# A change to a kernel

A Trainium2 kernel in Tile. Each change is traced through the code before it is run; then its result is given, and at the end why.

## The inputs

From the reference program:

~~~python
D_MODEL = 1024
BATCH = 1
SEQ = 1024
DEPTH = 1
HEAD_DIM = 64
N_META = 16
BLOCK = 128
NEG_INF = -1e30
SWA_WINDOW = 128
SWA_Q_HEADS = 8
SWA_KV_HEADS = 2
SWA_GROUP = SWA_Q_HEADS // SWA_KV_HEADS
FOX_HEADS = 8
LRU_WIDTH = D_MODEL // 2
LRU_BLOCKS = 8
LRU_BLOCK_DIM = LRU_WIDTH // LRU_BLOCKS
CONV_WIDTH = 4
LRU_C = 8.0
REL_BUCKETS = 32
REL_MAX_DIST = 128
D_FF = ((-(-8 * D_MODEL // 3)) + 255) // 256 * 256
N_BRANCH = 3
SPLIT_SIZES = (
    SWA_Q_HEADS * HEAD_DIM,
    SWA_KV_HEADS * HEAD_DIM,
    SWA_KV_HEADS * HEAD_DIM,
    FOX_HEADS * HEAD_DIM,
    FOX_HEADS * HEAD_DIM,
    FOX_HEADS * HEAD_DIM,
    FOX_HEADS,
    LRU_WIDTH,
    LRU_WIDTH,
    N_BRANCH * D_MODEL,
)
IN_COLS = sum(SPLIT_SIZES)
kernel_name = "hybrid_swa_fox_rglru_block"
_drawn_inputs = setup_inputs
def setup_inputs(seed: int = 0) -> dict:
    key = jax.random.key(seed)
    ks = jax.random.split(key, 24)
    f32 = jnp.float32
    nrm = lambda k, shape, scale: jax.random.normal(k, shape, f32) * scale
    u = jax.random.uniform(ks[10], (DEPTH, LRU_WIDTH), f32, 0.9, 0.999)
    a0 = u ** (1.0 / LRU_C)
    return {
        "x": nrm(ks[0], (BATCH, SEQ, D_MODEL), 1.0),
        "meta_tokens": nrm(ks[1], (N_META, D_MODEL), 1.0),
        "rel_bias_table": nrm(ks[2], (REL_BUCKETS, SWA_Q_HEADS), 0.5),
        "norm_mix": 1.0 + nrm(ks[3], (DEPTH, D_MODEL), 0.02),
        "w_in": nrm(ks[4], (DEPTH, D_MODEL, IN_COLS), D_MODEL ** -0.5),
        "swa_sinks": nrm(ks[5], (DEPTH, SWA_Q_HEADS), 0.5),
        "fox_forget_bias": 2.0 + 3.0 * jax.random.uniform(ks[6], (DEPTH, FOX_HEADS), f32),
        "conv_w": nrm(ks[7], (DEPTH, CONV_WIDTH, LRU_WIDTH), CONV_WIDTH ** -0.5),
        "conv_b": nrm(ks[8], (DEPTH, LRU_WIDTH), 0.02),
        "lru_w_r": nrm(ks[9], (DEPTH, LRU_BLOCKS, LRU_BLOCK_DIM, LRU_BLOCK_DIM), LRU_BLOCK_DIM ** -0.5),
        "lru_b_r": nrm(ks[11], (DEPTH, LRU_WIDTH), 0.02),
        "lru_w_i": nrm(ks[12], (DEPTH, LRU_BLOCKS, LRU_BLOCK_DIM, LRU_BLOCK_DIM), LRU_BLOCK_DIM ** -0.5),
        "lru_b_i": nrm(ks[13], (DEPTH, LRU_WIDTH), 0.02),
        "lru_lambda": jnp.log(a0) - jnp.log1p(-a0),
        "w_branch": nrm(ks[14], (DEPTH, N_BRANCH, LRU_WIDTH, D_MODEL), LRU_WIDTH ** -0.5),
        "w_out": nrm(ks[15], (DEPTH, D_MODEL, D_MODEL), D_MODEL ** -0.5),
        "norm_ffn": 1.0 + nrm(ks[16], (DEPTH, D_MODEL), 0.02),
        "w_ffn_in": nrm(ks[17], (DEPTH, D_MODEL, 2 * D_FF), D_MODEL ** -0.5),
        "w_ffn_out": nrm(ks[18], (DEPTH, D_FF, D_MODEL), D_FF ** -0.5),
        "norm_final": 1.0 + nrm(ks[19], (D_MODEL,), 0.02),
    }
def setup_inputs(seed=0):
    import zlib
    import numpy as np
    out = dict(_drawn_inputs(seed))
    spreads = {}
    factors = {'norm_mix': 6.586,
     'swa_sinks': 8.0,
     'lru_b_r': 23.992,
     'lru_b_i': 21.561,
     'norm_ffn': 15.717,
     'norm_final': 8.028,
     'rel_bias_table': 3.207,
     'conv_b': 3.552}
    for name, (base, spread) in spreads.items():
        noise = np.random.default_rng([zlib.crc32(name.encode()), seed]).standard_normal(out[name].shape)
        drawn = base * np.exp(spread * noise) if base else spread * noise
        out[name] = __import__('jax').numpy.asarray(drawn.astype(out[name].dtype))
    for name, factor in factors.items():
        out[name] = (out[name] * factor).astype(out[name].dtype)
    return out
~~~

## The kernel

This version passes the check below. Parts that the changes do not touch are left out, as marked.

~~~python
import math
from contextlib import ExitStack
import concourse.bass as bass
import concourse.tile as tile
from concourse import mybir
from concourse.masks import make_identity
from concourse._compat import with_exitstack
F32 = mybir.dt.float32
F32R = mybir.dt.float32r
AF = mybir.ActivationFunctionType
ALU = mybir.AluOpType
PSUM = bass.MemoryType.PSUM
DRAM = bass.MemoryType.DRAM
P = 128
D = 1024
KT = D // P
NM = 16
S = 1024
T = NM + S
NB = S // P
W0 = NM + 512
WS = 576
LINE = 512
LEAD = LINE // 4 - NM
DFF = 2816
NF = DFF // P
NEG = -1e30
EPS = 1e-6
SCALE = 0.125
QA, KA, QF, KF, XC, YC, GT = 0, 4, 5, 9, 13, 17, 21
P_CW, P_CB, P_BR, P_BI, P_LM, P_NF = 0, 16, 20, 24, 28, 32
LRU_GAP = 3500.0
GAPS = (850.0, 480.0)
CREDIT = 8
LAG = 2
FOX_PIECES = [[144], [272], [400], [272, 256], [272, 384], [400, 384], [400, 512], [272, 384, 384]]
def f32(ap):
    return ap.bitcast(F32)
@with_exitstack
def hybrid_block(ctx, tc, h_in, w_in, w_v0, w_v1, w_bd, par, rows, gains, relt, onehot,
                 maskrow, cmask, w_br, w_out, w_fi, w_fo, out):
    nc = tc.nc
    act, dve, pool, pe = nc.scalar, nc.vector, nc.gpsimd, nc.tensor
    def dma(dst, src):
        nc.sync.dma_start(f32(dst) if dst.dtype == F32R else dst, f32(src) if src.dtype == F32R else src)
    def pad(pool, n):
        pool.tile([P, n // 4], F32, name=f"pad{uid[0]}")
        uid[0] += 1
    uid = [0]
    cp = ctx.enter_context(tc.tile_pool(name="const", bufs=1, side="left"))
    wp = ctx.enter_context(tc.tile_pool(name="wstream", bufs=2, side="left"))
    zp = ctx.enter_context(tc.tile_pool(name="z", bufs=2, side="left"))
    edge = ctx.enter_context(tc.tile_pool(name="edge", bufs=1, side="right"))
    pad(edge, LINE - 32)
    pad(cp, 128)
    ctxu = ctx.enter_context(ExitStack())
    up = ctxu.enter_context(tc.tile_pool(name="u", bufs=4, side="left"))
    ctx1 = ctx.enter_context(ExitStack())
    pp = ctx.enter_context(tc.tile_pool(name="psum", bufs=1, space=PSUM))
    dp = ctx.enter_context(tc.tile_pool(name="dram", bufs=1, space=DRAM))
    def nm(s):
        uid[0] += 1
        return f"{s}_{uid[0]}"
    def bank(tag, bufs, label):
        return pp.tile([P, 512], F32, tag=tag, bufs=bufs, name=nm(tag + label))
    mm_bank = lambda label="": bank("mm", 3, label)
    sc_bank = lambda label="": bank("sc", 2, label)
    tr_bank = lambda label="": bank("tr", 2, label)
    o_bank = lambda label="": bank("ob", 1, label)
    epst = cp.tile([P, 1], F32, name="epst")
    dve.memset(epst, EPS)
    warm = cp.tile([P, 1], F32, name="warm")
    act.activation(warm, epst, AF.Sqrt)
    ident = cp.tile([P, P], F32, name="ident")
    make_identity(nc, ident)
    cmt = cp.tile([P, P], F32, name="cmt")
    part = cp.tile([P, 40], F32, name="part")
    rowt = cp.tile([P, 16], F32, name="rowt")
    nsink = cp.tile([P, 8], F32, name="nsink")
    zall = cp.tile([P, 9, 8], F32, name="zall")
    lsc = cp.tile([P, 2, 4], F32, name="lsc")
    gz = dp.tile([24, P, S], F32, name="gz")
    vs = dp.tile([9, P, 10, P], F32, name="vs")
    osp = dp.tile([3, 2, 4, P, S], F32, name="osp")
    h1s = dp.tile([8, P, D], F32, name="h1s")
    cums = dp.tile([8, T], F32, name="cums")
    bts = dp.tile([8, 383], F32, name="bts")
    bss = dp.tile([P, 8, 383], F32, name="bss")
    def split(hi, lo, src, scale=None, pin=False):
        if scale is None:
            act.activation(hi, src, AF.Copy)
            i = dve.tensor_tensor(lo, src, f32(hi), ALU.subtract)
            if pin:
                tc.keep_in_program_order(i)
        else:
            act.activation(hi, src, AF.Copy, scale=scale)
            dve.scalar_tensor_tensor(lo, src, scale, f32(hi), ALU.mult, ALU.subtract)
    def load_w(src, n, pl=None, tag="w", bufs=None, lo_on_pool=False):
        pl = pl or wp
        kw = {} if bufs is None else dict(bufs=bufs)
        if n == D:
            raw = wp.tile([P, n], F32, tag="wr", name=nm("wr"))
        else:
            raw = pl.tile([P, n], F32, tag=tag + "r", name=nm(tag + "r"), **kw)
        dma(raw, src)
        hi = pl.tile([P, n], F32R, tag=tag + "h", name=nm(tag + "h"), **kw)
        lo = pl.tile([P, n], F32R, tag=tag + "l", name=nm(tag + "l"), **kw)
        if lo_on_pool:
            act.activation(hi, raw, AF.Copy)
            pool.tensor_tensor(lo, raw, f32(hi), ALU.subtract)
        else:
            split(hi, lo, raw)
        return hi, lo
    def mm3(ps, terms):
        n = 3 * len(terms)
        cost = ps.shape[-1] / 2.4 + 3
        i = 0
        for ah, al, bh, bl in terms:
            for a, b in ((ah, bh), (ah, bl), (al, bh)):
                pe.matmul(ps, a, b, start=i == 0, stop=i == n - 1)
                i += 1
            yield 3 * cost
    def run(gen):
        for _ in gen:
            pass
    def log_sigmoid(dst, z, pl, shape):
        e, s, s2, a = (pl.tile(shape, F32, name=nm("ls")) for _ in range(4))
        dve.scalar_tensor_tensor(e, z, -1.0, z, ALU.mult, ALU.min)
        act.activation(e, e, AF.Exp)
        dve.tensor_scalar(s, e, 2.0, None, ALU.add)
        dve.reciprocal(s, s)
        dve.tensor_tensor(s, s, e, ALU.mult)
        dve.tensor_tensor(s2, s, s, ALU.mult)
        dve.tensor_scalar(a, s2, 1.0 / 17, 1.0 / 15, ALU.mult, ALU.add)
        for c in (13, 11, 9, 7, 5, 3, 1):
            dve.tensor_tensor(a, a, s2, ALU.mult)
            dve.tensor_scalar(a, a, 1.0 / c, None, ALU.add)
        dve.tensor_tensor(a, a, s, ALU.mult)
        dve.tensor_scalar(s, z, 0.0, None, ALU.min)
        dve.scalar_tensor_tensor(dst, a, -2.0, s, ALU.mult, ALU.add)
    def rstd_from(q, n):
        e = cp.tile([P, 1], F32, tag="re", bufs=4, name=nm("re"))
        r = cp.tile([P, 1], F32, tag="rs", bufs=4, name=nm("rs"))
        first = q[:n, 0:1]
        if q.shape[-1] > 2:
            tc.keep_in_program_order(dve.tensor_tensor(r[:n], first, q[:n, 1:2], ALU.add))
            first = r[:n]
        dve.tensor_scalar(e[:n], first, 1.0 / D, EPS, ALU.mult, ALU.add)
        act.activation(r[:n], q[:n, -1:], AF.Sqrt, bias=e[:n], scale=1.0 / D)
        dve.reciprocal(r[:n], r[:n])
        return r
    def rstd_of(x, n, junk):
        q = cp.tile([P, 2], F32, tag="sq2", bufs=4, name=nm("sq"))
        for i in range(2):
            act.activation(junk[i], x[i], AF.Square, accum_out=q[:n, i:i + 1])
        return rstd_from(q, n)
    def halves(x):
        return x[:, :512], x[:, 512:]
    def to_feature_major(xg, n, uh, ul, off):
        for half in range(2):
            pt = tr_bank()
            for i in range(4):
                k = 4 * half + i
                pe.transpose(pt[:, i * P:i * P + n], xg[:n, k * P:(k + 1) * P], ident[:n, :n])
            src = pt.rearrange("p (i q) -> p i q", i=4)[:, :, :n]
            ks = slice(4 * half, 4 * half + 4)
            split(uh[:, ks, off:off + n], ul[:, ks, off:off + n], src)
    def u_tile(c, a):
        if c:
            return up.tile([P, KT, 512], F32R, tag="u1", bufs=2, name=f"u{a}1")
        t = up.tile([P, LEAD + KT * WS + NM], F32R, tag="u0", bufs=2, name=f"u{a}0")
        return t[:, LEAD:LEAD + KT * WS].rearrange("p (k t) -> p k t", k=KT)
    uh = [u_tile(c, "h") for c in range(2)]
    ul = [u_tile(c, "l") for c in range(2)]
    FULL = ((0, 0, 272, 0), (0, 272, 256, 272), (1, 0, 512, 528))
    REAL = ((0, NM, 512, 0), (1, 0, 512, 512))
    def proj_chunk(j, w, chunk, sink):
        c, off, n, t0 = chunk
        ps = mm_bank(f"_w{j}")
        yield from mm3(ps[:, :n], [(w[0][:, k * P:(k + 1) * P], w[1][:, k * P:(k + 1) * P],
                                    uh[c][:, k, off:off + n], ul[c][:, k, off:off + n]) for k in range(KT)])
        sink(ps, n, t0)
    def proj(j, chunks, sink, w=None):
        w = w or load_w(w_in[j], D)
        for chunk in chunks:
            yield from proj_chunk(j, w, chunk, sink)
    done = set()
    def drive(main, side, gap):
        more = True
        def step():
            nonlocal more
            try:
                return next(main)
            except StopIteration:
                more = False
                return 0
        credit = 0
        for key in side:
            while key is not None and key not in done and more:
                credit = min(credit + step(), CREDIT * gap())
            assert key is None or key in done, key
            while more and credit < gap():
                credit += step()
            credit = max(credit - gap(), 0)
        while more:
            step()
    lru_in = {}
    def x_sinks(pl, m):
        xr = pl.tile([P, 3 + T], F32, tag="xr", bufs=4, name=nm("xr"))
        y = pl.tile([P, S], F32, tag="y", bufs=4, name=nm("y"))
        pool.memset(xr[:, 0:3], 0.0)
        lru_in[m] = (xr, y)
        def xsink(ps, n, t0):
            act.activation(xr[:, 3 + t0:3 + t0 + n], ps[:, :n], AF.Copy)
        def ysink(ps, n, t0):
            act.activation(y[:, t0:t0 + n], ps[:, :n], AF.Copy)
        return xsink, ysink
    ra = ctx1.enter_context(tc.tile_pool(name="ra", bufs=1, side="right", reuse_waits="tile"))
    pad(ra, 128)
    with tc.tile_pool(name="r0", bufs=1, side="right", reuse_waits="tile") as r0:
        gbc = r0.tile([P, D], F32, name="gbc")
        def rows_of(t):
            return (NM, 0) if t == 0 else (P, NM + (t - 1) * P)
        def load_x(t):
            n, t0 = rows_of(t)
            xt = r0.tile([P, D], F32, tag="xt", bufs=4, name=nm("xt"))
            dma(xt[:n], h_in[t0:t0 + n])
            return xt
        def norm_in(t, xt):
            to_feature_major(*normed(t, xt))
        def normed(t, xt):
            n, t0 = rows_of(t)
            c, off = (0, t0) if t0 < W0 else (1, t0 - W0)
            xg = r0.tile([P, D], F32, tag="xg", bufs=3, name=nm("xg"))
            q = cp.tile([P, 1], F32, tag="sq", bufs=4, name=nm("sq"))
            act.activation(xg[:n], xt[:n], AF.Square, accum_out=q[:n])
            act.activation(q[:n], q[:n], AF.Sqrt, bias=epst[:n], scale=1.0 / D)
            dve.reciprocal(q[:n], q[:n])
            for x, y, z in zip(*(halves(v[:n]) for v in (xg, xt, gbc))):
                dve.scalar_tensor_tensor(x, y, q[:n], z, ALU.mult, ALU.mult)
            return xg, n, uh[c], ul[c], off
# ... lines 242 to 250 left out
        rt = r0.tile([32, 8], F32, name="rt")
        oh = r0.tile([32, 383], F32, name="oh")
        mr = r0.tile([8, 383], F32, name="mr")
# ... lines 254 to 282 left out
        bb = r0.tile([P, 8, 383], F32, name="bb")
# ... lines 284 to 290 left out
    r1 = ctx1.enter_context(tc.tile_pool(name="r1", bufs=1, side="right", reuse_waits="tile"))
    def lru(m, bdh, bdl):
# ... lines 293 to 295 left out
        def t1(tag, dt=F32):
            return r1.tile([P, T], dt, tag=tag, bufs=1, name=nm(tag))
# ... lines 298 to 308 left out
        act.activation(th, th, AF.Tanh, scale=math.sqrt(2.0 / math.pi))
# ... lines 310 to 320 left out
        act.activation(w, r, AF.Tanh, scale=lsc[:, 0, m:m + 1])
        act.activation(r, r, AF.Exp, scale=lsc[:, 1, m:m + 1])
# ... lines 323 to 337 left out
    def lru_side():
        bdh, bdl = load_w(w_bd, D, r1, "bd")
        pad(r1, 448)
        log_sigmoid(lsc[:, 1], part[:, P_LM:P_LM + 4], r1, [P, 4])
        dve.tensor_scalar(lsc[:, 0], lsc[:, 1], -4.0, None, ALU.mult)
        dve.tensor_scalar(lsc[:, 1], lsc[:, 1], 8.0, None, ALU.mult)
        for m in range(4):
            yield ("lru", m)
            yield from lru(m, bdh, bdl)
    def lru_main():
# ... lines 348 to 354 left out
        lf = rv.tile([P, 9, 8], F32, name="lf")
# ... lines 356 to 360 left out
        cum = rv.tile([8, T], F32, name="cum")
        one = rv.tile([8, 1], F32, name="one")
# ... lines 363 to 373 left out
    def values(i, src, ncol):
        vh = rv.tile([P, KT, ncol], F32R, tag="vh", bufs=1, name=nm("vh"))
        vl = rv.tile([P, KT, ncol], F32R, tag="vl", bufs=1, name=nm("vl"))
        for k in range(0, KT, 2):
            raw = wp.tile([P, 2 * ncol], F32, tag="wr", name=nm("wr"))
            dma(raw, src[:, k * ncol:(k + 2) * ncol])
            split(vh[:, k:k + 2], vl[:, k:k + 2], raw.rearrange("p (k c) -> p k c", k=2))
        for t in range(9):
# ... lines 382 to 387 left out
            st = rv.tile([P, 5, 2, 64], F32R, tag="vst", bufs=2, name=nm("vst"))
# ... lines 389 to 392 left out
    with tc.tile_pool(name="rv", bufs=1, side="right", reuse_waits="tile") as rv:
        drive(lru_main(), lru_side(), lambda: LRU_GAP)
    ctx1.close()
    with ExitStack() as ctx2:
        r2 = ctx2.enter_context(tc.tile_pool(name="r2", bufs=1, side="right", reuse_waits="tile"))
        rq = ctx2.enter_context(tc.tile_pool(name="rq", bufs=1, side="right", reuse_waits="tile"))
        rk = ctx2.enter_context(tc.tile_pool(name="rk", bufs=1, side="right", reuse_waits="tile"))
        def at(shape, dt, tag, bufs):
            return (rk if tag == "k" else rq if tag == "q" else r2).tile(shape, dt, tag=tag, bufs=bufs, name=nm(tag))
        def q_proj(j, st):
            st += [at([P, S], F32R, "q", 3) for _ in range(2)]
            def sink(ps, n, t0):
                sl = slice(t0, t0 + n)
                for h in range(2):
                    a, b = slice(64 * h, 64 * h + 64), slice(64 - 64 * h, 128 - 64 * h)
                    act.activation(st[h][a, sl], ps[a, :n], AF.Copy, scale=SCALE)
                    dve.scalar_tensor_tensor(st[h][b, sl], ps[a, :n], SCALE, f32(st[h][a, sl]),
                                             ALU.mult, ALU.subtract)
            yield from proj(j, REAL, sink)
        def k_proj(j, st):
            st += [[at([P, T], F32R, "k", 6) for _ in range(2)] for _ in range(2)]
            def sink(ps, n, t0):
                sl = slice(t0, t0 + n)
                for h in range(2):
                    a = slice(64 * h, 64 * h + 64)
                    split(st[h][0][a, sl], st[h][1][a, sl], ps[a, :n])
            yield from proj(j, FULL, sink)
            for h in range(2):
                a, b = slice(64 * h, 64 * h + 64), slice(64 - 64 * h, 128 - 64 * h)
                for x in st[h]:
                    dma(x[b], x[a])
        def load_v(h):
            v = at([P, 9, P], F32R, "v", 2)
            if h == 0:
                pad(r2, 320 + 5632)
            pool.memset(f32(v[:, 0]), 0.0)
            dma(v[:, 1:], vs[1:, :, h].rearrange("t p c -> p t c"))
            dma(v[:NM, 0], vs[0, :NM, h])
            return v
        def out_sum(ob, ot, h, q0, n):
            a, b = slice(64 * h, 64 * h + 64), slice(64 - 64 * h, 128 - 64 * h)
            o = ot[a, q0:q0 + n]
            act.activation(o, ob[b, :n], AF.Copy)
            dve.tensor_tensor(o, ob[a, :n], o, ALU.add)
        def spill_o(g, m, ot):
            for c in range(2):
                sl = slice(512 * c, 512 * c + 512)
                oh_, ol_ = at([P, 512], F32R, "ph", 3), at([P, 512], F32R, "pl", 3)
                split(oh_, ol_, ot[:, sl])
                dma(osp[g, 0, m, :, sl], oh_)
                dma(osp[g, 1, m, :, sl], ol_)
        def pv_pieces(pieces, vt, ob):
            n_mm = 2 * sum(len(g) for g in pieces)
            count = 0
            pend = []
            def pv(todo, ph, pl):
                nonlocal count
                for c, a, b, q0 in todo:
                    for x in (ph, pl):
                        pe.matmul(ob[:, q0:q0 + b - a], vt[:, c], x[:, a:b],
                                  start=count == 0, stop=count == n_mm - 1, skip_group_check=True)
                        count += 1
# ... lines 455 to 548 left out
        def fox_values(h, t, st, vt, ot):
            ob = o_bank()
            last = 2 * t + 2
            def piece(c):
                k0 = 0 if c == 0 else NM + P * (c - 1)
                if c == last:
                    return c, [st[1][:, k0:k0 + P]], P
                return c, [st[i][:, k0:k0 + P] for i in range(2)], 0
            pieces = [[piece(0), piece(last)]]
            pieces += [[piece(x) for x in range(c, min(c + 2, last))] for c in range(1, last, 2)]
            yield from pv_pieces(pieces, vt, ob)
            out_sum(ob, ot, h, 256 * t, 256)
        def interleave(a, b):
            yield next(a)
            live = [a, iter(b)]
            while live:
                for g in list(live):
                    try:
                        yield next(g)
                    except StopIteration:
                        live.remove(g)
        stacks = {}
        def side():
            prev = iter(())
            for g in range(2):
                mixer[0] = g
                for m in range(4):
                    yield ("q", g, m)
                    yield ("k", g, m if g else 0)
                    qst, kst = stacks["q", g, m], stacks["k", g, m if g else 0]
                    ot = at([P, S], F32, "o", 2)
                    for h in range(2):
                        head = 2 * m + h
                        if g == 0:
                            if head % 4 == 0:
                                vt = load_v(head // 4)
                            bt = at([P, T], F32, "nb", 2)[:, :256]
                            flat = bss.rearrange("q h i -> q (h i)")
                            dma(bt, bass.AP(flat.tensor, flat.offset + head * 383 + 127,
                                            [[8 * 383 - 1, P], [1, 256]]))
                        else:
                            vt = load_v(2 + head)
                            nb = at([P, T], F32, "nb", 2)
                            dma(nb, cums[head:head + 1].partition_broadcast(P))
                            nbd = at([P, NB, P], F32, "nbd", 2)
                            pool.tensor_tensor(
                                nbd, nb[:, NM:].rearrange("p (j k) -> p j k", j=NB),
                                cmt.rearrange("p (j k) -> p j k", j=1).to_broadcast([P, NB, P]), ALU.add)
                            nbd = nbd.rearrange("p j k -> p (j k)")
                        for u in range(4 if g else 2):
                            st = []
                            if g == 0:
                                sc = swa_scores(m, h, u, qst, kst, bt, st)
                            else:
                                sc = fox_scores(h, u, qst, kst, nb, nbd, st)
                            yield from interleave(sc, prev)
                            prev = fox_values(h, u, st, vt, ot) if g else swa_values(m, h, u, st[0], vt, ot)
                            if u == (3 if g else 1) and h == 1:
                                prev = then(prev, spill_o, g, m, ot)
                        ready.add((g, m, h))
            yield from prev
        def then(gen, f, *args):
            yield from gen
            f(*args)
# ... lines 613 to 620 left out
        def gate(j):
            def zsink(ps, n, t0):
                zt = zp.tile([P, 512], F32, tag="z", bufs=2, name=nm("z"))
                act.activation(zt, ps[:, :n], AF.Copy)
                dma(gz[j, :, t0:t0 + n], zt)
            yield from proj(GT + j, REAL, zsink)
        def main():
            yield from gate(gates.pop(0))
            while crit or gates:
                if crit and (crit[0][2] is None or crit[0][2] in ready or not gates):
                    key, j, _ = crit.pop(0)
                    st = stacks[key] = []
                    yield from (q_proj if key[0] == "q" else k_proj)(j, st)
                    done.add(key)
                else:
                    yield from gate(gates.pop(0))
        drive(main(), side(), lambda: GAPS[mixer[0]])
    ctxu.close()
    mp = ctx.enter_context(tc.tile_pool(name="m4", bufs=16, side="left", reuse_waits="tile"))
    bp = ctx.enter_context(tc.tile_pool(name="b4", bufs=8, side="right", reuse_waits="tile"))
    def hl_tile(pl):
        t = pl.tile([P, D], F32R, tag="m4", name=nm("hl"))
        return t[:, :512], t[:, 512:]
    def o_tiles(pl):
        return [[pl.tile([P, S], F32R, tag="m4", name=nm("o4")) for k in range(4)]
                for a in range(2)]
    def load_o(o, g, k):
        for a in range(2):
            dma(o[a][k], osp[g, a, k])
    def fetch(g, m, tp):
        raw = (zp if g == 1 else tp).tile([P, 512], F32, tag="z", bufs=2, name=nm("wb"))
        dma(raw, w_br[g, m])
        sgs = [tp.tile([P, 512], F32, tag="sg", bufs=4, name=nm("sg")) for c in range(2)]
        for c in range(2):
            dma(sgs[c], gz[8 * g + m, :, 512 * c:512 * c + 512])
        return raw, sgs
    def branch(g, m, o, fetched, sink):
        raw, sgs = fetched
        wh, wl = (wp.tile([P, 512], F32R, tag=x, name=nm(x)) for x in ("wh", "wl"))
        split(wh, wl, raw)
        for c in range(2):
            sl = slice(512 * c, 512 * c + 512)
            sg = sgs[c]
            act.activation(sg, sg, AF.Sigmoid)
            ps = mm_bank(f"_br{g}{m}")
            run(mm3(ps, [(wh[:, k * P:(k + 1) * P], wl[:, k * P:(k + 1) * P], o[0][k][:, sl], o[1][k][:, sl])
                         for k in range(4)]))
            sink(c, sl, ps, sg)
    macc = []
    with tc.tile_pool(name="r3", bufs=16, side="right", reuse_waits="tile") as r3:
        oA, oC, oF = o_tiles(r3), o_tiles(r3), o_tiles(bp)
        for g, o in ((0, oA), (2, oC)):
            for k in range(4):
                load_o(o, g, k)
        todo = [(g, m) for m in range(8) for g in (0, 2)]
        def step(g, m, o, sink):
            i = 2 * m + g // 2
            f = ahead.pop(0)
            if i + 2 < len(todo):
                ahead.append(fetch(*todo[i + 2], r3))
            branch(g, m, o, f, sink)
        ahead = [fetch(*x, r3) for x in todo[:2]]
        for m in range(8):
            if m >= 4:
                load_o(oF, 1, m - 4)
            acc = mp.tile([P, S], F32, tag="m4", name=nm("macc"))
            macc.append(acc)
            step(0, m, oA, lambda c, sl, ps, sg: dve.tensor_tensor(acc[:, sl], ps, sg, ALU.mult))
            def sink(c, sl, ps, sg):
                dve.tensor_tensor(sg, ps, sg, ALU.mult)
                pool.tensor_tensor(acc[:, sl], sg, acc[:, sl], ALU.add)
            step(2, m, oC, sink)
    mt = [[None] * KT for _ in range(2)]
    u2 = [[], []]
    with tc.tile_pool(name="r4", bufs=1, side="right", reuse_waits="tile") as r4:
        woh = r4.tile([P, KT, D], F32R, name="woh")
        wol = r4.tile([P, KT, D], F32R, name="wol")
        with tc.tile_pool(name="r4a", bufs=1, side="right", reuse_waits="tile") as r4a:
            def fetch_f(m):
                raw = wp.tile([P, D], F32, tag="wr", name=nm("wor"))
                f = fetch(1, m, r4a)
                dma(raw, w_out[m * P:(m + 1) * P])
                return f, raw
            late = []
            ahead = fetch_f(0)
            for m in range(8):
                f, raw = ahead
                if m < 7:
                    ahead = fetch_f(m + 1)
                def sink(c, sl, ps, sg):
                    dve.tensor_tensor(sg, ps, sg, ALU.mult)
                    pool.tensor_tensor(sg, sg, macc[m][:, sl], ALU.add)
                    mt[c][m] = hl_tile(mp)
                    late.append((*mt[c][m], sg))
                    if len(late) > 1:
                        split(*late.pop(0), pin=True)
                branch(1, m, oF, f, sink)
                split(woh[:, m], wol[:, m], raw)
            split(*late.pop(0))
        with tc.tile_pool(name="r4b", bufs=1, side="right", reuse_waits="tile") as r4b:
            for c in range(2):
                u2[c] = [hl_tile(mp if c else bp) for k in range(KT)]
                for tt in range(4 * c, 4 * c + 4):
                    ht = r4.tile([P, D], F32, tag="ht", bufs=2, name=nm("ht"))
                    dma(ht, h_in[NM + tt * P:NM + (tt + 1) * P])
                    t0 = (tt - 4 * c) * P
                    q = slice(t0, t0 + P)
                    for half in range(2):
                        n = slice(512 * half, 512 * half + 512)
                        ps = mm_bank(f"_wo{tt}")
                        run(mm3(ps, [(mt[c][k][0][:, q], mt[c][k][1][:, q], woh[:, k, n], wol[:, k, n])
                                     for k in range(KT)]))
                        dve.tensor_tensor(ht[:, n], ps, ht[:, n], ALU.add)
                    dma(h1s[tt], ht)
                    xg = r4b.tile([P, D], F32, tag="xg", bufs=1, name=nm("xg"))
                    r = rstd_of(halves(ht), P, halves(xg))
                    dve.tensor_scalar(xg, ht, r, None, ALU.mult)
                    for half in range(2):
                        pt = tr_bank()
                        for i in range(4):
                            k = 4 * half + i
                            pe.transpose(pt[:, i * P:(i + 1) * P], xg[:, k * P:(k + 1) * P], ident)
                        for i in range(4):
                            k = 4 * half + i
                            split(u2[c][k][0][:, q], u2[c][k][1][:, q], pt[:, i * P:(i + 1) * P],
                                  part[:, P_NF + k:P_NF + k + 1])
    with tc.tile_pool(name="r5", bufs=1, side="right", reuse_waits="tile") as r5:
        acc = []
        for tt in range(8):
            a = r5.tile([P, D], F32, name=f"acc{tt}")
            dma(a, h1s[tt])
            acc.append(a)
        gfc = r5.tile([P, D], F32, name="gfc")
        dma(gfc, gains[1:2].partition_broadcast(P))
        def finish(tt, q, o):
            r = rstd_from(q, P)
            act.activation(o[0], o[0], AF.Copy, scale=r)
            dve.tensor_scalar(o[1], o[1], r, None, ALU.mult)
            for half in (1, 0):
                dma(out[tt * P:(tt + 1) * P, 512 * half:512 * half + 512], o[half])
        fin = {}
        for f0 in range(0, NF, 2):
            fow, at_ = [], []
            for f in range(f0, f0 + 2):
                w = [load_w(w_fi[f + NF * i], D) for i in range(2)]
                at_.append([hl_tile(mp) for c in range(2)])
                for c in range(2):
                    pg, pv = (mm_bank(f"_{x}{f}") for x in "gu")
                    for ps, (wh, wl) in zip((pg, pv), w):
                        run(mm3(ps, [(wh[:, k * P:(k + 1) * P], wl[:, k * P:(k + 1) * P], *u2[c][k])
                                     for k in range(KT)]))
                    sg = r5.tile([P, 512], F32, tag="sg", bufs=2, name=nm("sg"))
                    act.activation(sg, pg, AF.Sigmoid)
                    dve.tensor_tensor(sg, pg, sg, ALU.mult)
                    dve.tensor_tensor(sg, pv, sg, ALU.mult)
                    split(*at_[-1][c], sg)
                raw = wp.tile([P, D], F32, tag="wr", name=nm("for"))
                dma(raw, w_fo[f * P:(f + 1) * P])
                fh = r5.tile([P, D], F32R, tag="fh", bufs=3, name=nm("fh"))
                fl = r5.tile([P, D], F32R, tag="fl", bufs=3, name=nm("fl"))
                split(fh, fl, raw)
                fow.append((fh, fl))
            for tt in range(8):
                c, t0 = tt // 4, (tt % 4) * P
                q = slice(t0, t0 + P)
                last = f0 == NF - 2
                cols = [slice(0, 512), slice(512, D)]
                if last and tt == 7:
                    cols[1:] = [slice(512, 768), slice(768, D)]
                if last:
                    fin[tt] = (cp.tile([P, len(cols)], F32, tag=f"sf{len(cols)}", bufs=2, name=nm("sf")),
                               [r5.tile([P, 512], F32, tag="o", bufs=6, name=nm("o")) for _ in range(2)])
                for i, n in enumerate(cols):
                    w = n.stop - n.start
                    ps = (tr_bank, sc_bank)[i % 2](f"_fo{f0}")[:, :w]
                    run(mm3(ps, [(at_[i][c][0][:, q], at_[i][c][1][:, q], fow[i][0][:, n], fow[i][1][:, n])
                                 for i in range(2)]))
                    if last and tt > 0 and i == 1:
                        finish(tt - 1, *fin[tt - 1])
                    dve.tensor_tensor(acc[tt][:, n], ps, acc[tt][:, n], ALU.add)
                    if last:
                        sums, o = fin[tt]
                        junk = r5.tile([P, 512], F32, tag="jk", bufs=2, name=nm("jk"))
                        act.activation(junk[:, :w], acc[tt][:, n], AF.Square, accum_out=sums[:, i:i + 1])
                        g = o[n.start // 512][:, n.start % 512:n.start % 512 + w]
                        if w == 512:
                            pool.tensor_tensor(g, acc[tt][:, n], gfc[:, n], ALU.mult)
        for n in cols[1:]:
            tc.keep_in_program_order(dve.tensor_tensor(o[1][:, n.start - 512:n.stop - 512], acc[7][:, n],
                                                       gfc[:, n], ALU.mult))
        finish(7, *fin[7])
def _bias_tables():
    import numpy as np
    onehot = np.zeros((32, 383), np.float32)
    mask = np.full((1, 383), NEG, np.float32)
    for i in range(383):
        d = 255 - i
        if 0 <= d < 128:
            b = d if d < 16 else min(16 + int(math.log(d / 16) / math.log(8) * 16), 31)
            onehot[b, i] = 1.0
            mask[0, i] = 0.0
    return onehot, mask
def kernel(**inputs):
    import numpy as np
    import concourse.bacc as bacc
    from concourse.bass_utils import run_bass_kernel_spmd
    a = {k: np.asarray(v) for k, v in inputs.items()}
    w = a["w_in"][0]
    def tiles(x, k):
        n = x.shape[1] // P
        return x.reshape(k, P, n, P).transpose(2, 1, 0, 3).reshape(n, P, k * P)
    def kmajor(x):
        return x.reshape(KT, P, x.shape[1]).transpose(1, 0, 2).reshape(P, -1)
    def channels(x):
        return x.reshape(-1, P).T
    w_fm = np.concatenate([w[:, 0:640], w[:, 768:1792], w[:, 2312:6408]], axis=1)
    bd = np.zeros((4, 2, P, P), np.float32)
    for i, name in enumerate(("lru_w_r", "lru_w_i")):
        for m in range(4):
            for b in range(2):
# ... lines 841 to 843 left out
    arrays = dict(
        h_in=np.concatenate([a["meta_tokens"], a["x"][0]], axis=0),
        w_in=tiles(w_fm, KT),
        w_v0=kmajor(np.concatenate([w[:, 640:768], w[:, 1792:1984]], axis=1)),
        w_v1=kmajor(w[:, 1984:2312]),
# ... lines 849 to 858 left out
        w_out=a["w_out"][0],
        w_fi=tiles(a["w_ffn_in"][0], KT),
        w_fo=a["w_ffn_out"][0],
    )
    nc = bacc.Bacc("TRN2", target_bir_lowering=False, num_devices=1)
    feed, args = {}, {}
    for name, x in arrays.items():
        feed[f"{name}_dram"] = np.ascontiguousarray(x)
        args[name] = nc.dram_tensor(f"{name}_dram", x.shape, F32, kind="ExternalInput").ap()
    out = nc.dram_tensor("out_dram", (S, D), F32, kind="ExternalOutput").ap()
    with tile.TileContext(nc) as tc:
        hybrid_block(tc, out=out, **args)
    r = run_bass_kernel_spmd(nc, [feed], core_ids=[0])
    return r.results[0]["out_dram"].reshape(1, S, D)
~~~

## The check

Each version is built for the chip and then run in the instruction-level simulator with its race detector on. The run must end, and the outputs must be finite and agree with the reference within bounds. A version can fail by a data race, a semaphore race, a deadlock, NaN or inf, wrong values, a read of memory that it has not written, or a refusal by the build. The simulator fills memory that was never written with NaN and refuses most reads of bytes that still belong to an earlier tile. Tile gives a tile its slot at its first write; tiles of one tag take their slots in the order in which the code first writes them, while other ready work may be reordered; a deadlock over slots is found when the kernel is built.

## Change 1, to the kernel above

~~~diff
--- before.py
+++ after.py
@@ -111,13 +111,13 @@
         else:
             split(hi, lo, raw)
         return hi, lo
-    def mm3(ps, terms):
+    def mm3(ps, terms, first=True):
         n = 3 * len(terms)
         cost = ps.shape[-1] / 2.4 + 3
         i = 0
         for ah, al, bh, bl in terms:
             for a, b in ((ah, bh), (ah, bl), (al, bh)):
-                pe.matmul(ps, a, b, start=i == 0, stop=i == n - 1)
+                pe.matmul(ps, a, b, start=first and i == 0, stop=i == n - 1, skip_group_check=not first)
                 i += 1
             yield 3 * cost
     def run(gen):
@@ -636,11 +636,15 @@
                     yield from gate(gates.pop(0))
         drive(main(), side(), lambda: GAPS[mixer[0]])
     ctxu.close()
-    mp = ctx.enter_context(tc.tile_pool(name="m4", bufs=16, side="left", reuse_waits="tile"))
-    bp = ctx.enter_context(tc.tile_pool(name="b4", bufs=8, side="right", reuse_waits="tile"))
+    ctx4 = ctx.enter_context(ExitStack())
+    mp = ctx4.enter_context(tc.tile_pool(name="m4", bufs=16, side="left", reuse_waits="tile"))
+    bp = ctx4.enter_context(tc.tile_pool(name="b4", bufs=8, side="right", reuse_waits="tile"))
     def hl_tile(pl):
         t = pl.tile([P, D], F32R, tag="m4", name=nm("hl"))
         return t[:, :512], t[:, 512:]
+    def pair_tile(pl):
+        return [pl.tile([P, D], F32R, tag="m4", name=nm("pt")).rearrange("p (k t) -> p k t", k=2)
+                for a in range(2)]
     def o_tiles(pl):
         return [[pl.tile([P, S], F32R, tag="m4", name=nm("o4")) for k in range(4)]
                 for a in range(2)]
@@ -719,7 +723,7 @@
             split(*late.pop(0))
         with tc.tile_pool(name="r4b", bufs=1, side="right", reuse_waits="tile") as r4b:
             for c in range(2):
-                u2[c] = [hl_tile(mp if c else bp) for k in range(KT)]
+                u2[c] = [pair_tile(mp if c else bp) for k in range(KT // 2)]
                 for tt in range(4 * c, 4 * c + 4):
                     ht = r4.tile([P, D], F32, tag="ht", bufs=2, name=nm("ht"))
                     dma(ht, h_in[NM + tt * P:NM + (tt + 1) * P])
@@ -742,73 +746,225 @@
                             pe.transpose(pt[:, i * P:(i + 1) * P], xg[:, k * P:(k + 1) * P], ident)
                         for i in range(4):
                             k = 4 * half + i
-                            split(u2[c][k][0][:, q], u2[c][k][1][:, q], pt[:, i * P:(i + 1) * P],
+                            split(*(x[:, k % 2, q] for x in u2[c][k // 2]), pt[:, i * P:(i + 1) * P],
                                   part[:, P_NF + k:P_NF + k + 1])
+    NJ = NF // 2
+    asp = [dp.tile([NJ, P, 512], F32, name=f"asp{i}") for i in range(7)]
+    bsp = {i: dp.tile([NJ, P, 512], F32, name=f"bsp{i}") for i in (2, 3, 4, 6)}
+    def sub(eng, o, a, b):
+        eng.tensor_tensor(o, a, b, ALU.subtract)
+    def add(eng, o, a, b):
+        eng.tensor_tensor(o, a, b, ALU.add)
     with tc.tile_pool(name="r5", bufs=1, side="right", reuse_waits="tile") as r5:
-        acc = []
-        for tt in range(8):
-            a = r5.tile([P, D], F32, name=f"acc{tt}")
-            dma(a, h1s[tt])
-            acc.append(a)
-        gfc = r5.tile([P, D], F32, name="gfc")
+        def t5(tag, bufs, n=512):
+            return r5.tile([P, n], F32, tag=tag, bufs=bufs, name=nm(tag))
+        def product(ps, a, b, first=True):
+            run(mm3(ps, [(a[:, 0, k * P:(k + 1) * P], a[:, 1, k * P:(k + 1) * P],
+                          b[k // 2][0][:, k % 2], b[k // 2][1][:, k % 2]) for k in range(4)], first))
+        def operand(pl, tag, bufs, src):
+            t = pl.tile([P, 2, 512], F32R, tag=tag, bufs=bufs, name=nm(tag))
+            split(t[:, 0], t[:, 1], src)
+            return t
+        def swiglu_plain(f):
+            w = [load_w(w_fi[f + NF * i], D) for i in range(2)]
+            at_ = []
+            for c in range(2):
+                pg, pv = (mm_bank(f"_{x}{f}") for x in "gu")
+                for ps, (wh, wl) in zip((pg, pv), w):
+                    run(mm3(ps, [(wh[:, k * P:(k + 1) * P], wl[:, k * P:(k + 1) * P],
+                                  u2[c][k // 2][0][:, k % 2], u2[c][k // 2][1][:, k % 2]) for k in range(KT)]))
+                sg = t5("a", 6)
+                act.activation(sg, pg, AF.Sigmoid)
+                dve.tensor_tensor(sg, pg, sg, ALU.mult)
+                dve.tensor_tensor(sg, pv, sg, ALU.mult)
+                at_.append(sg)
+            return at_
+        def fetch_fi(f, i):
+            w = []
+            for s in range(2):
+                pl = r5 if i % 2 else wp
+                raw = pl.tile([P, D], F32, tag="wr", bufs=2, name=nm("wr"))
+                dma(raw, w_fi[f + NF * s])
+                w.append(halves(raw))
+            return w
+        def swiglu(f, w, bb):
+            (a11, a12), (a21, a22) = w
+            b11, b21, b22, t1, t2, t3, t4 = bb
+            p1, p2, p5 = mm_bank(f"_s{f}"), sc_bank(f"_s{f}"), tr_bank(f"_s{f}")
+            g0, g1, u1 = (t5("c", 6) for _ in range(3))
+            s0, s1 = (t5("a", 6) for _ in range(2))
+            s2 = t5("s2", 2)
+            product(p1, operand(wp, "wh", 2, a11), b11)
+            act.activation(g0, p1, AF.Copy)
+            product(p2, operand(wp, "wl", 2, a12), b21)
+            add(dve, g0, p2, g0)
+            act.activation(s0, g0, AF.Sigmoid)
+            dve.tensor_tensor(s0, g0, s0, ALU.mult)
+            sub(pool, a21, a11, a21)
+            sub(pool, s2, a22, a21)
+            product(p1, operand(r5, "ar", 3, s2), t2, False)
+            act.activation(g1, p1, AF.Copy)
+            add(pool, a11, s2, a11)
+            product(p5, operand(r5, "ar", 3, a11), t1)
+            act.activation(u1, p5, AF.Copy)
+            product(p1, operand(r5, "ar", 3, a21), t3, False)
+            add(dve, u1, p1, u1)
+            sub(pool, a12, a12, s2)
+            product(p5, operand(wp, "wh", 2, a12), b22, False)
+            add(dve, g1, p5, g1)
+            act.activation(s1, g1, AF.Sigmoid)
+            dve.tensor_tensor(s1, g1, s1, ALU.mult)
+            dve.tensor_tensor(s1, u1, s1, ALU.mult)
+            product(p1, operand(wp, "wl", 2, a22), t4, False)
+            dve.tensor_tensor(s0, p1, s0, ALU.mult)
+            return [s0, s1]
+        def combine():
+            b11, b21 = u2[0][:2], u2[0][2:]
+            b12, b22 = u2[1][:2], u2[1][2:]
+            t3, t2, t1 = ([pair_tile(pl) for _ in range(2)] for pl in (r5, mp, mp))
+            engines = (dve, pool)
+            for i, e in enumerate(engines):
+                h, l = (f32(x) for x in t3[i])
+                sub(e, l, f32(b22[i][0]), f32(b12[i][0]))
+                sub(e, h, f32(b22[i][1]), f32(b12[i][1]))
+                add(e, l, l, h)
+                l2 = f32(t2[i][1])
+                add(e, l2, l, f32(b11[i][0]))
+                add(e, l2, l2, f32(b11[i][1]))
+            for i, e in enumerate(engines):
+                l2, l1 = f32(t2[i][1]), f32(t1[i][1])
+                sub(e, l1, f32(b22[i][0]), l2)
+                add(e, l1, l1, f32(b22[i][1]))
+            t4 = [pair_tile(mp) for _ in range(2)]
+            for i, e in enumerate(engines):
+                l2, l4 = f32(t2[i][1]), f32(t4[i][1])
+                sub(e, l4, f32(b21[i][0]), l2)
+                add(e, l4, l4, f32(b21[i][1]))
+            for t in (t2, t1, t3, t4):
+                for hi, lo in t:
+                    split(hi, lo, f32(lo))
+            return b11, b21, b22, t1, t2, t3, t4
+        def spill(i, j, x):
+            dma(asp[i][j], x)
+        def combine_w(j):
+            raws = []
+            for i in range(2):
+                raw = t5("fo", 2, D)
+                dma(raw, w_fo[(j + NJ * i) * P:(j + NJ * i + 1) * P])
+                raws += halves(raw)
+            b11, b12, b21, b22 = raws
+            t2 = t5("t2", 1)
+            sub(pool, b12, b22, b12)
+            add(pool, t2, b12, b11)
+            sub(pool, b11, b22, t2)
+            sub(pool, b21, b21, t2)
+            for i, x in ((2, t2), (3, b11), (4, b12), (6, b21)):
+                dma(bsp[i][j], x)
+        def combine_a(j, a11, a21, a12, a22):
+            s2 = t5("t2", 1)
+            spill(1, j, a12)
+            spill(6, j, a22)
+            sub(pool, a21, a11, a21)
+            sub(pool, s2, a22, a21)
+            add(pool, a11, s2, a11)
+            sub(pool, a12, a12, s2)
+            for i, x in ((2, s2), (3, a11), (4, a21), (5, a12)):
+                spill(i, j, x)
+        for j in range(NJ):
+            if j == 0:
+                first = swiglu_plain(0)
+                ws = fetch_fi(NJ, 0)
+                bb = combine()
+            else:
+                first = swiglu(j, fetch_fi(j, 1), bb)
+                ws = fetch_fi(j + NJ, 0)
+            spill(0, j, first[0])
+            combine_w(j)
+            combine_a(j, *first, *swiglu(j + NJ, ws, bb))
+    ctx4.close()
+    with tc.tile_pool(name="r6", bufs=1, side="right", reuse_waits="tile") as r6:
+        def h_tile(tt, half):
+            t = r6.tile([P, 512], F32, name=f"h{tt}{half}")
+            dma(t, h1s[tt, :, 512 * half:512 * half + 512])
+            return t
+        def right_operand(i, j):
+            if i in bsp:
+                return bsp[i][j]
+            row, half = {0: (j, 0), 1: (j + NJ, 0), 5: (j + NJ, 1)}[i]
+            return w_fo[row * P:(row + 1) * P, 512 * half:512 * half + 512]
+        def operands(i, j):
+            raw = wp.tile([P, 2, 512], F32, tag=("wr", "wh", "wl")[j % 3], bufs=2, name=nm("raw"))
+            dma(raw[:, 0], asp[i][j])
+            dma(raw[:, 1], right_operand(i, j))
+            hi = r6.tile([P, 2, 512], F32R, tag="ph", bufs=15, name=nm("fh"))
+            lo = r6.tile([P, 2, 512], F32R, tag="pl", bufs=15, name=nm("fl"))
+            split(hi, lo, raw)
+            return hi, lo
+        def product2(i, banks, first=True, by_token=None):
+            def mm(x, ops, js):
+                q = slice(x * P, (x + 1) * P)
+                n = 3 * len(js)
+                c = 0
+                for j in js:
+                    hi, lo = ops[j]
+                    for a, b in ((hi, hi), (hi, lo), (lo, hi)):
+                        pe.matmul(banks[x], a[:, 0, q], b[:, 1], start=first and j == 0 and c == 0,
+                                  stop=j == NJ - 1 and c % 3 == 2, skip_group_check=True)
+                        c += 1
+            if by_token is None:
+                for j in range(NJ):
+                    ops = {j: operands(i, j)}
+                    for x in range(4):
+                        mm(x, ops, [j])
+            else:
+                ops = [operands(i, j) for j in range(NJ)]
+                for x in range(4):
+                    mm(x, ops, range(NJ))
+                    by_token(x)
+        xb = [mm_bank("_x0"), mm_bank("_x1"), mm_bank("_x2"), o_bank("_x3")]
+        yb = [sc_bank("_y0"), sc_bank("_y1"), tr_bank("_y2"), tr_bank("_y3")]
+        sums = [cp.tile([P, 2], F32, tag="sf2", bufs=8, name=nm("sf")) for _ in range(8)]
+        def total(tt, half):
+            o = ho[tt][half]
+            junk = r6.tile([P, 512], F32, tag="jk", bufs=2, name=nm("jk"))
+            act.activation(junk, o, AF.Square, accum_out=sums[tt][:, half:half + 1])
+        def finish(tt):
+            r = rstd_from(sums[tt], P)
+            for half in range(2):
+                sl = slice(512 * half, 512 * half + 512)
+                o = ho[tt][half]
+                dve.scalar_tensor_tensor(o, o, r, gfc[:, sl], ALU.mult, ALU.mult)
+                dma(out[tt * P:(tt + 1) * P, sl], o)
+        product2(0, yb)
+        gfc = r6.tile([P, D], F32, name="gfc")
         dma(gfc, gains[1:2].partition_broadcast(P))
-        def finish(tt, q, o):
-            r = rstd_from(q, P)
-            act.activation(o[0], o[0], AF.Copy, scale=r)
-            dve.tensor_scalar(o[1], o[1], r, None, ALU.mult)
-            for half in (1, 0):
-                dma(out[tt * P:(tt + 1) * P, 512 * half:512 * half + 512], o[half])
-        fin = {}
-        for f0 in range(0, NF, 2):
-            fow, at_ = [], []
-            for f in range(f0, f0 + 2):
-                w = [load_w(w_fi[f + NF * i], D) for i in range(2)]
-                at_.append([hl_tile(mp) for c in range(2)])
-                for c in range(2):
-                    pg, pv = (mm_bank(f"_{x}{f}") for x in "gu")
-                    for ps, (wh, wl) in zip((pg, pv), w):
-                        run(mm3(ps, [(wh[:, k * P:(k + 1) * P], wl[:, k * P:(k + 1) * P], *u2[c][k])
-                                     for k in range(KT)]))
-                    sg = r5.tile([P, 512], F32, tag="sg", bufs=2, name=nm("sg"))
-                    act.activation(sg, pg, AF.Sigmoid)
-                    dve.tensor_tensor(sg, pg, sg, ALU.mult)
-                    dve.tensor_tensor(sg, pv, sg, ALU.mult)
-                    split(*at_[-1][c], sg)
-                raw = wp.tile([P, D], F32, tag="wr", name=nm("for"))
-                dma(raw, w_fo[f * P:(f + 1) * P])
-                fh = r5.tile([P, D], F32R, tag="fh", bufs=3, name=nm("fh"))
-                fl = r5.tile([P, D], F32R, tag="fl", bufs=3, name=nm("fl"))
-                split(fh, fl, raw)
-                fow.append((fh, fl))
-            for tt in range(8):
-                c, t0 = tt // 4, (tt % 4) * P
-                q = slice(t0, t0 + P)
-                last = f0 == NF - 2
-                cols = [slice(0, 512), slice(512, D)]
-                if last and tt == 7:
-                    cols[1:] = [slice(512, 768), slice(768, D)]
-                if last:
-                    fin[tt] = (cp.tile([P, len(cols)], F32, tag=f"sf{len(cols)}", bufs=2, name=nm("sf")),
-                               [r5.tile([P, 512], F32, tag="o", bufs=6, name=nm("o")) for _ in range(2)])
-                for i, n in enumerate(cols):
-                    w = n.stop - n.start
-                    ps = (tr_bank, sc_bank)[i % 2](f"_fo{f0}")[:, :w]
-                    run(mm3(ps, [(at_[i][c][0][:, q], at_[i][c][1][:, q], fow[i][0][:, n], fow[i][1][:, n])
-                                 for i in range(2)]))
-                    if last and tt > 0 and i == 1:
-                        finish(tt - 1, *fin[tt - 1])
-                    dve.tensor_tensor(acc[tt][:, n], ps, acc[tt][:, n], ALU.add)
-                    if last:
-                        sums, o = fin[tt]
-                        junk = r5.tile([P, 512], F32, tag="jk", bufs=2, name=nm("jk"))
-                        act.activation(junk[:, :w], acc[tt][:, n], AF.Square, accum_out=sums[:, i:i + 1])
-                        g = o[n.start // 512][:, n.start % 512:n.start % 512 + w]
-                        if w == 512:
-                            pool.tensor_tensor(g, acc[tt][:, n], gfc[:, n], ALU.mult)
-        for n in cols[1:]:
-            tc.keep_in_program_order(dve.tensor_tensor(o[1][:, n.start - 512:n.stop - 512], acc[7][:, n],
-                                                       gfc[:, n], ALU.mult))
-        finish(7, *fin[7])
+        ho = [[h_tile(tt, half) for half in range(2)] for tt in range(8)]
+        for x in range(4):
+            add(dve, ho[x][0], yb[x], ho[x][0])
+        product2(1, xb)
+        for x in range(4):
+            add(dve, ho[x][0], xb[x], ho[x][0])
+            total(x, 0)
+        product2(2, yb, False)
+        for x in range(4):
+            add(dve, ho[x][1], yb[x], ho[x][1])
+        product2(3, xb)
+        for x in range(4):
+            add(dve, ho[4 + x][1], xb[x], ho[4 + x][1])
+        product2(4, yb, False)
+        for x in range(4):
+            add(dve, ho[4 + x][1], yb[x], ho[4 + x][1])
+            total(4 + x, 1)
+        product2(5, xb, False)
+        for x in range(4):
+            add(dve, ho[x][1], xb[x], ho[x][1])
+            total(x, 1)
+            finish(x)
+        def last(x):
+            add(dve, ho[4 + x][0], yb[x], ho[4 + x][0])
+            total(4 + x, 0)
+            finish(4 + x)
+        product2(6, yb, False, last)
 def _bias_tables():
     import numpy as np
     onehot = np.zeros((32, 383), np.float32)
~~~

### Trace

1. The hunks, in order.
 - `mm3` gains `first`, which sets `start` and `skip_group_check`.
 - Pools `mp` (16 slots, left) and `bp` (8 slots, right) move to `ctx4`; `pair_tile(pl)` makes two `[P, D]` F32R tiles of tag `m4`.
 - `u2[c]` becomes 4 pairs of `[P, 2, 512]` views.
 - The r4b `split` writes `x[:, k % 2, q]`.
 - New DRAM tiles `asp`, `bsp`.
 - The r5 body becomes a seven-product block scheme: `swiglu`, `combine`, `combine_w`, `combine_a`, with banks mm/sc/tr and tags a, c, s2, ar, wr, fo, t2, m4.
 - `ctx4.close()`, then r6: tags ph, pl, jk, tiles h*, gfc, with all eight banks as `xb` and `yb`.

2. Indices of `u2`. For k = 0, 5, 7 the writer uses pair 0, 2, 3 and column block 0, 1, 1; `swiglu_plain` reads `u2[c][k // 2][0][:, k % 2]`, the same places. All 128-token ranges of a block are written by four `tt` trips. The layout agrees.

3. Is the first product set algebraically right? With a11, a12 the gate halves over K and a21, a22 the up halves:
 - `sub(pool, a21, a11, a21)` gives S3 = a11 - a21.
 - `sub(pool, s2, a22, a21)` gives S2 = a21 + a22 - a11.
 - `add(pool, a11, s2, a11)` gives S1 = a21 + a22.
 - `sub(pool, a12, a12, s2)` gives S4.
 - In `combine`, t3 = b22 - b12, t2 = t3 + b11, t1 = b22 - t2 = b12 - b11, t4 = b21 - t2.

 Bank `p1` holds P1, then P1+P6, then +P7, then + a22·t4. g0 = P1+P2 is the gate for tokens 0; u1 = P5+P1+P6+P7 is up for tokens 1; g1 = P1+P6+P5+P3 is the gate for tokens 1; the last `p1` is up for tokens 0, the sign of t4 matching the addition. Values are right.

4. Accumulation flags: `product(p1, ..., t2, False)` follows a read of `p1` by ScalarE. The Trainium skill's PSUM page states that a matmul without `first_mm` adds where the written bit is set, that engine reads do not change the bits, and that a synchronised read mid-group is allowed. `p1`, `p2`, `p5` are separate banks, so no other group's start clears `p1`'s bits. Closed by `start=first and i == 0` together with `skip_group_check=not first`.

5. Second product set. `combine_w` makes b12 := b22 - b12, t2 := b12 + b11, b11 := b22 - t2, b21 := b21 - t2, stored under 4, 2, 3, 6; `right_operand` supplies 0, 1, 5 from `w_fo`, (j,0), (j+NJ,0), (j+NJ,1), which are b11, b21, b22. `asp` 0 to 6 receive a11, a12, S2, S1, S3, S4, a22. The totals: `ho[x][0]` gets P1+P2; `ho[x][1]` gets U2 plus P5+P3; `ho[4+x][1]` gets P5 plus U3; `ho[4+x][0]` gets U3 plus the negated P4. Each pairing is right, and every `asp[i][j]`, `bsp[i][j]` for j = 0..10 is written before r6.

6. Slots of `mp`. `u2[1]` takes 8; t2 and t1 take 4 each, reaching 16; t4 needs 4 more. Is that a cycle? b12 (4 tiles, `u2[1][:2]`) is last read by the t3 subtraction and by `swiglu_plain(0)`, both written before t4's first write, and `combine` returns no b12. Those four slots come free, so t4 fits: 8 + 8 - 4 + 4 = 16. The `mt` tiles that filled `mp` earlier end with the `w_out` matmuls. This count closes.

7. Slots of t3. The line is `t3, t2, t1 = ([pair_tile(pl) for _ in range(2)] for pl in (r5, mp, mp))`. For `pl = r5`, `pair_tile` calls `pl.tile([P, D], F32R, tag="m4", name=nm("pt"))` twice per pair, two pairs: four tiles of tag `m4` in r5. No `bufs` is passed, so the pool's own count holds. It is `tc.tile_pool(name="r5", bufs=1, ...)`: one slot for four tiles. Distinct names do not separate them, since an explicit tag is given; `mp` has 16 and `bp` has 8, but r5 has 1.

8. Run of `combine`, i = 0:
 - `sub(e, l, f32(b22[0][0]), f32(b12[0][0]))` first-writes `t3[0][1]`, which takes the only r5 `m4` slot.
 - `sub(e, h, f32(b22[0][1]), f32(b12[0][1]))` first-writes `t3[0][0]`, which needs a slot of the same tag, so it waits for the release of `t3[0][1]`.
 - The release of `t3[0][1]` depends on all its accessors. One is the next line, `add(e, l, l, h)`, which reads `h`, that is `t3[0][0]`, not yet written.

 So `h` waits for `l` to be released, and `l` cannot be released until `h` is written. No reordering helps: if `h` took the slot first, `l` would wait on `h`, whose reader is the same `add`, which needs `l`. Even past that, t3 is read by `product(p1, operand(r5, "ar", 3, a21), t3, False)` in every later `swiglu`, so all four tiles must live together. A cycle over slots.

9. Is another pool usage reaching a refusal earlier? Right-side r5 bytes per partition, in KiB: wr 8, c 12, a 12, s2 4, ar 12, t2 2, fo 8, m4 4 = 62. With bp 32, mp 64, wp 24, zp 4, const and edge about 3, the sum is about 189 KiB, below the roughly 208 the skill's SBUF page gives as usable. r6: ph 60, pl 60, h 32, gfc 4, jk 4 = 160, plus about 31 on the left and edge, with `mp` and `bp` closed. Space is not refused.

10. Operand legality. The Pool subtractions read and write only SBUF (`a21`, `s2`, `raws`, t3 halves); PSUM is read only by ScalarE and VectorE (`act.activation(g0, p1, ...)`, `add(dve, g0, p2, g0)`). Each VectorE op has at most one PSUM input. The final `split(hi, lo, f32(lo))` works in place after reading `lo`, and leaves both F32R tiles written in that dtype.

11. Remaining slots: `product2(6, yb, False, last)` holds 11 pairs at once against 15 slots of `ph` and `pl`; raw tags rotate over three of two buffers. Eight banks: mm 3, ob 1, sc 2, tr 2, the same totals as the pool. In r5 `a` holds 4 live of 6. These close.

12. Weighing. The arithmetic, banks and space close; the one fault is step 8, met on every schedule, with slot assignment at build time before anything runs. The forecast is that scheduling cannot place the second t3 tile and the build reports the deadlock over the single `m4` slot of r5.

Verdict before the run: it deadlocks (chance of passing: 4 in 100).

### Result

The version deadlocked.

~~~text
DeadlockException: Deadlock detected!
Tile pt_1747_9865 (needed by I-9878, InstTensorTensor from kernel.py::755) is waiting for a slot of tag 'm4' of pool 'r5' (bufs=1); all of that tag's slots are held by pt_1748_9866.
Tile wr_1823_10363 (needed by I-10364, InstDMACopy from kernel.py::45) is waiting for a slot of tag 'wr' of pool 'r5' (bufs=2); all of that tag's slots are held by wr_1783_10070, wr_1784_10072.
Tile fo_1843_10502 (needed by I-10503, InstDMACopy from kernel.py::45) is waiting for a slot of tag 'fo' of pool 'r5' (bufs=2); all of that tag's slots are held by fo_1803_10209, fo_1804_10211.
Tile ar_1796_10119 (needed by I-10120, InstActivation from kernel.py::91) is waiting for a slot of tag 'ar' of pool 'r5' (bufs=3); all of that tag's slots are held by ar_1777_9974, ar_1778_9991, ar_1779_10007.
Tile wr_1841_10497 (needed by I-10498, InstDMACopy from kernel.py::45) is waiting for a slot of tag 'wr' of pool 'wstream' (bufs=2); all of that tag's slots are held by wr_1801_10204, wr_1802_10206.
Tile wh_1815_10231 (needed by I-10232, InstActivation from kernel.py::91) is waiting for a slot of tag 'wh' of pool 'wstream' (bufs=2); all of that tag's slots are held by wh_1780_10024, wh_1799_10169.
Tile wl_1816_10247 (needed by I-10248, InstActivation from kernel.py::91) is waiting for a slot of tag 'wl' of pool 'wstream' (bufs=2); all of that tag's slots are held by wl_1781_10043, wl_1800_10188.
If the tiles on a line above must be live at the same time, raise bufs= for their tag or give some of them another tag.
  line 1025, in kernel: with tile.TileContext(nc) as tc:
~~~

## Trying a fix

Steps 7 and 8 found this fault. The message's `pt_1748_9866` is `t3[0][1]`, holding the one `m4` slot of `r5` (`bufs=1`); `pt_1747_9865` is `t3[0][0]`, waiting at `I-9878`. A repair must supply four slots. The `wr`, `fo`, `ar`, `wh` and `wl` waits lie downstream.

~~~diff
--- before.py
+++ after.py
@@ -643,6 +643,6 @@
         t = pl.tile([P, D], F32R, tag="m4", name=nm("hl"))
         return t[:, :512], t[:, 512:]
-    def pair_tile(pl):
-        return [pl.tile([P, D], F32R, tag="m4", name=nm("pt")).rearrange("p (k t) -> p k t", k=2)
+    def pair_tile(pl, **kw):
+        return [pl.tile([P, D], F32R, tag="m4", name=nm("pt"), **kw).rearrange("p (k t) -> p k t", k=2)
                 for a in range(2)]
     def o_tiles(pl):
@@ -822,5 +822,6 @@
             b11, b21 = u2[0][:2], u2[0][2:]
             b12, b22 = u2[1][:2], u2[1][2:]
-            t3, t2, t1 = ([pair_tile(pl) for _ in range(2)] for pl in (r5, mp, mp))
+            t3 = [pair_tile(r5, bufs=4) for _ in range(2)]
+            t2, t1 = ([pair_tile(mp) for _ in range(2)] for _ in range(2))
             engines = (dve, pool)
             for i, e in enumerate(engines):
~~~

Four slots hold both pairs of `t3` for all of `r5`, so no first write waits on another `t3` tile. The cost is 12 KiB per partition: `r5` grows from 62 to 74 KiB. Beside the same `mp` and `bp`, `r4` with `r4a` already takes 80 KiB, so space should hold. The remaining risk is a later slot wait or a numerical bound that the deadlock hid; the counts show neither a cycle nor a wrong product. Chance of passing: 86 in 100.

The patched version was refused by the build.

~~~text
DOES NOT COMPILE: [INTERNAL_ERROR] [NCC_INLA001] Unhandled exception with message: === BIR verification failed ===
Reason: Instruction output is consumed by FP32r matmult I-9978 but is not rounded to FP32r
Instruction: I-9880
Opcode: TensorTensor
Instruction Source: (TensorTensor: I-9880)Source Kernel "kernel:"File "kernel.py",line 757
Output index: 0
Argument AP:
Access Pattern: [[1024,128],[1,1024]]
Offset: 0
Memory Location: {pt_1752_9870}@SB<0,76416>(128x4096)#Internal DebugInfo: <pt_1752_9870||[128, 1024]>
[cut]
~~~

### A second try, on top of the first

The first cause was right: the wait on `m4` of `r5` is gone, and a fault that it hid now shows. The message, cut at its end, names `pt_1752_9870`, which is `t2[0][1]`: `t3` has names 1747 to 1750. `I-9880`, through the helper `add`, is the first write of `l2`. That name is `f32(t2[i][1])`, so a plain F32 sum goes into a tile that FP32r matmul `I-9978` consumes. The later in-place `split` rounds it, yet the build still refuses the earlier write. The views of `t3`, `t1` and `t4` make the same slip. Retyping these outputs as F32R would round each sum before the split and lose its low part. A repair has to supply F32 staging. The `fo` and `wr` tiles of `r5` serve, as neither tag is used before `combine`.

~~~diff
--- before.py
+++ after.py
@@ -822,27 +822,24 @@
             b11, b21 = u2[0][:2], u2[0][2:]
             b12, b22 = u2[1][:2], u2[1][2:]
-            t3 = [pair_tile(r5, bufs=4) for _ in range(2)]
-            t2, t1 = ([pair_tile(mp) for _ in range(2)] for _ in range(2))
-            engines = (dve, pool)
-            for i, e in enumerate(engines):
-                h, l = (f32(x) for x in t3[i])
-                sub(e, l, f32(b22[i][0]), f32(b12[i][0]))
-                sub(e, h, f32(b22[i][1]), f32(b12[i][1]))
-                add(e, l, l, h)
-                l2 = f32(t2[i][1])
-                add(e, l2, l, f32(b11[i][0]))
-                add(e, l2, l2, f32(b11[i][1]))
-            for i, e in enumerate(engines):
-                l2, l1 = f32(t2[i][1]), f32(t1[i][1])
-                sub(e, l1, f32(b22[i][0]), l2)
-                add(e, l1, l1, f32(b22[i][1]))
-            t4 = [pair_tile(mp) for _ in range(2)]
-            for i, e in enumerate(engines):
-                l2, l4 = f32(t2[i][1]), f32(t4[i][1])
-                sub(e, l4, f32(b21[i][0]), l2)
-                add(e, l4, l4, f32(b21[i][1]))
-            for t in (t2, t1, t3, t4):
-                for hi, lo in t:
-                    split(hi, lo, f32(lo))
+            def stage(tag):
+                return t5(tag, 2, D).rearrange("p (k t) -> p k t", k=2)
+            t1, t2, t3, t4 = [], [], [], []
+            for i, e in enumerate((dve, pool)):
+                s3, s2 = stage("fo"), stage("wr")
+                sub(e, s3, f32(b22[i][0]), f32(b12[i][0]))
+                sub(e, s2, f32(b22[i][1]), f32(b12[i][1]))
+                add(e, s3, s3, s2)
+                t3.append(pair_tile(r5, bufs=4))
+                split(*t3[i], s3)
+                add(e, s2, s3, f32(b11[i][0]))
+                add(e, s2, s2, f32(b11[i][1]))
+                t2.append(pair_tile(mp))
+                split(*t2[i], s2)
+                for t, b in ((t1, b22), (t4, b21)):
+                    s = stage("fo")
+                    sub(e, s, f32(b[i][0]), s2)
+                    add(e, s, s, f32(b[i][1]))
+                    t.append(pair_tile(mp))
+                    split(*t[i], s)
             return b11, b21, b22, t1, t2, t3, t4
         def spill(i, j, x):
~~~

Each matmul operand built in `combine` is now written only by `split`, as F32R, and sums keep full F32 in staging. `fo` and `wr` need no new bytes, so `r5` stays at 74 KiB. Two `fo` slots rotate after each split. In `mp`, eight tiles fit beside `u2[1]`, and the last four take the slots of b12, whose readers stand earlier. The risk left is another build refusal or a tight error bound. Chance of passing: 84 in 100.

The patched version passed the check.

The run confirms the two edits together: no deadlock over slots, no refusal, outputs within bounds; it was not on a chip. The patch cures both faults and keeps the seven-product scheme. The sums borrow `fo` and `wr` slots of `r5`, so the first loads into those tags wait until the sums in those slots have been read. No run tested the loop's new order apart from the F32 staging, or the staging without `bufs=4`.

## Why change 1 failed

Tiles of one explicit tag share the slots of the pool that makes them, whatever their names; this comes from the code and the first message. In the passing kernel the callers of tag `m4` used only `mp`, `bp` and `r3`, with 16, 8 and 16 slots, so a helper without `bufs` was safe. `bufs=4` alone removed the deadlock but did not pass.

The second rule comes from the build's refusal: an instruction output such as this `TensorTensor` sum, in a tile that an FP32r matmul consumes, has to be rounded to FP32r. It does not reach every F32 write: the passing kernel fills its `v` tiles, which are matmul operands, with `pool.memset(f32(v[:, 0]), 0.0)` and with DMAs through `f32(dst)`. The rule was applied to an early sum even though the in-place `split` rewrites the same bytes before the matmul. The passing kernel kept its sums apart: `split` read an F32 tile or a PSUM bank and wrote separate F32R tiles, as `split(*late.pop(0))` does with `sg`. The last patch restores that pattern.

On a chip. The build stops while the instructions are being ordered, so no program exists and nothing reaches a chip.

The trace in hindsight. Steps 7 and 8 decided the first fault and hold: the run bears out the pool, the tag, the single slot and the order of the two tiles, while the count of four comes from the code. Step 8's later `swiglu` reads were an extra reason that the message does not need.

Step 10 is where the second fault lay. It took the final in-place `split` as enough for operand legality, and the build judged the F32 sum written earlier into the same tile; the step had to ask who else writes each F32R tile. Step 12's "the one fault" was therefore one short.

Recounts: step 6 gives 8 + 4 + 4 = 16, then four freed and four taken. Step 9's 62 KiB for `r5` becomes 74 with the three added slots, and its 160 KiB for r6 holds. The patched version's pass supports the space, flags and arithmetic of steps 3 to 5, 9 and 11 that it keeps.

To carry over. When a helper that allocates under a fixed tag is called with a different pool, count the tiles it makes that must be live together against that pool's own `bufs`, unless the call passes its own, since the slot count does not follow the tag from one pool to another. Where those tiles feed FP32r matmuls, list all their writers as well: scratch sums belong in F32 tiles of their own.
